# A change to a kernel

A Trainium2 kernel in Tile. Each change is traced through the code before it is run; then its result is given, and at the end why.

## The reference

~~~python
import jax, jax.numpy as jnp
from jax import lax
import numpy as np
D_MODEL = 2048
BATCH = 1
SEQ = 128
DEPTH = 1
DEC_BATCH = 1
DEC_SEQ = 512
PAST_LEN = 128
GRID_W = 64
N_HEADS = 8
QK_NOPE_DIM = 128
ROPE_DIM = 64
V_DIM = 128
KV_RANK = 256
ATTN_W = N_HEADS * V_DIM
CONV_W = D_MODEL - ATTN_W
CONV_K = 3
Q_COLS = N_HEADS * (QK_NOPE_DIM + ROPE_DIM)
IN_COLS = Q_COLS + KV_RANK + ROPE_DIM + 3 * CONV_W
D_FF = -(-8 * D_MODEL // (3 * 256)) * 256
Q_BLOCK = 128
ROPE_THETA = 10000.0
EPS = 1e-6
kernel_name = "hybrid_mla_shortconv_diffusion_step"
def _rms_norm(x, g):
    xf = x.astype(jnp.float32)
    y = xf * lax.rsqrt(jnp.mean(xf * xf, axis=-1, keepdims=True) + EPS)
    return (y * g.astype(jnp.float32)).astype(x.dtype)
def _axial_rope(length):
    rows = length // GRID_W
    row = jnp.repeat(jnp.arange(rows, dtype=jnp.float32), GRID_W)
    col = jnp.tile(jnp.arange(GRID_W, dtype=jnp.float32), rows)
    n_freq = ROPE_DIM // 4
    inv = ROPE_THETA ** (-jnp.arange(n_freq, dtype=jnp.float32) / n_freq)
    ang = jnp.concatenate([row[:, None] * inv, col[:, None] * inv], axis=-1)
    return jnp.cos(ang), jnp.sin(ang)
def _apply_rope(x, cos, sin):
    xf = x.astype(jnp.float32)
    x1, x2 = xf[..., :ROPE_DIM // 2], xf[..., ROPE_DIM // 2:]
    return jnp.concatenate([x1 * cos - x2 * sin, x2 * cos + x1 * sin], axis=-1).astype(x.dtype)
def _decompress(ckv, w_uk, w_uv):
    return (jnp.einsum('blr,rhd->blhd', ckv, w_uk),
            jnp.einsum('blr,rhd->blhd', ckv, w_uv))
def _attention(q_nope, q_rope, k_nope, k_rope, v):
    b, lq, h, _ = q_nope.shape
    nb = lq // Q_BLOCK
    scale = (QK_NOPE_DIM + ROPE_DIM) ** -0.5
    qn = q_nope.reshape(b, nb, Q_BLOCK, h, QK_NOPE_DIM).transpose(1, 0, 2, 3, 4)
    qr = q_rope.reshape(b, nb, Q_BLOCK, h, ROPE_DIM).transpose(1, 0, 2, 3, 4)
    def block(args):
        qn_b, qr_b = args
        s = (jnp.einsum('bqhd,bkhd->bhqk', qn_b, k_nope)
             + jnp.einsum('bqhr,bkr->bhqk', qr_b, k_rope))
        p = jax.nn.softmax(s.astype(jnp.float32) * scale, axis=-1).astype(v.dtype)
        return jnp.einsum('bhqk,bkhd->bqhd', p, v)
    o = lax.map(block, (qn, qr))
    return o.transpose(1, 0, 2, 3, 4).reshape(b, lq, h * V_DIM)
def _short_conv(bg, cg, u, w):
    z = cg * u
    zp = jnp.pad(z, ((0, 0), (1, 1), (0, 0)))
    y = zp[:, :-2] * w[0] + zp[:, 1:-1] * w[1] + zp[:, 2:] * w[2]
    return bg * y
def _layer(x, mod, rope, ctx_ckv, ctx_kr, w_in, g_kv, w_uk, w_uv, w_conv,
           g_attn_out, g_conv_out, w_out, g_norm1, g_norm2, w_gate_up, w_down):
    b, l, _ = x.shape
    shift1, scale1, gate1, shift2, scale2, gate2 = jnp.split(mod, 6, axis=-1)
    h = _rms_norm(x, g_norm1) * (1 + scale1) + shift1
    proj = h @ w_in
    o1 = Q_COLS
    o2 = o1 + KV_RANK
    o3 = o2 + ROPE_DIM
    q, ckv, kr, bg, cg, u = jnp.split(proj, [o1, o2, o3, o3 + CONV_W, o3 + 2 * CONV_W], axis=-1)
    ckv = _rms_norm(ckv, g_kv)
    q = q.reshape(b, l, N_HEADS, QK_NOPE_DIM + ROPE_DIM)
    q_nope, q_rope = q[..., :QK_NOPE_DIM], q[..., QK_NOPE_DIM:]
    k_nope, v = _decompress(ckv, w_uk, w_uv)
    if rope is None:
        k_rope = kr
    else:
        cos, sin = rope
        q_rope = _apply_rope(q_rope, cos[None, :, None, :], sin[None, :, None, :])
        kr_lat = _apply_rope(kr, cos[None], sin[None])
        ck_nope, cv = _decompress(ctx_ckv, w_uk, w_uv)
        k_nope = jnp.concatenate([ck_nope, k_nope], axis=1)
        v = jnp.concatenate([cv, v], axis=1)
        k_rope = jnp.concatenate([ctx_kr, kr_lat], axis=1)
    attn = _attention(q_nope, q_rope, k_nope, k_rope, v)
    conv = _short_conv(bg, cg, u, w_conv)
    mixed = jnp.concatenate([_rms_norm(attn, g_attn_out), _rms_norm(conv, g_conv_out)], axis=-1) @ w_out
    x = x + gate1 * mixed
    h2 = _rms_norm(x, g_norm2) * (1 + scale2) + shift2
    gte, up = jnp.split(h2 @ w_gate_up, 2, axis=-1)
    x = x + gate2 * ((jax.nn.silu(gte) * up) @ w_down)
    return x, ckv, kr
def setup_inputs(seed: int = 0) -> dict:
    key = jax.random.key(seed)
    ks = jax.random.split(key, 24)
    f32 = jnp.float32
    def nrm(k, shape, s=1.0):
        return jax.random.normal(k, shape, f32) * s
    def gain(k, shape):
        return 1.0 + 0.05 * jax.random.normal(k, shape, f32)
    return {
        'x_prompt': nrm(ks[0], (BATCH, SEQ, D_MODEL)),
        'x_sample': nrm(ks[1], (DEC_BATCH, DEC_SEQ, D_MODEL)),
        'cache_ckv': nrm(ks[2], (DEC_BATCH, DEPTH, PAST_LEN, KV_RANK)),
        'cache_krope': nrm(ks[3], (DEC_BATCH, DEPTH, PAST_LEN, ROPE_DIM)),
        'c': nrm(ks[4], (DEC_BATCH, D_MODEL)),
        'c_ctx': nrm(ks[5], (D_MODEL,)),
        'w_ada': nrm(ks[6], (DEPTH, D_MODEL, 6 * D_MODEL), 0.5 * D_MODEL ** -0.5),
        'b_ada': nrm(ks[7], (DEPTH, 6 * D_MODEL), 0.02),
        'g_norm1': gain(ks[8], (DEPTH, D_MODEL)),
        'w_in': nrm(ks[9], (DEPTH, D_MODEL, IN_COLS), D_MODEL ** -0.5),
        'g_kv': gain(ks[10], (DEPTH, KV_RANK)),
        'w_uk': nrm(ks[11], (DEPTH, KV_RANK, N_HEADS, QK_NOPE_DIM), KV_RANK ** -0.5),
        'w_uv': nrm(ks[12], (DEPTH, KV_RANK, N_HEADS, V_DIM), KV_RANK ** -0.5),
        'w_conv': nrm(ks[13], (DEPTH, CONV_K, CONV_W), CONV_K ** -0.5),
        'g_attn_out': gain(ks[14], (DEPTH, ATTN_W)),
        'g_conv_out': gain(ks[15], (DEPTH, CONV_W)),
        'w_out': nrm(ks[16], (DEPTH, D_MODEL, D_MODEL), D_MODEL ** -0.5),
        'g_norm2': gain(ks[17], (DEPTH, D_MODEL)),
        'w_gate_up': nrm(ks[18], (DEPTH, D_MODEL, 2 * D_FF), D_MODEL ** -0.5),
        'w_down': nrm(ks[19], (DEPTH, D_FF, D_MODEL), D_FF ** -0.5),
        'g_final': gain(ks[20], (D_MODEL,)),
    }
def reference(x_prompt, x_sample, cache_ckv, cache_krope, c, c_ctx, w_ada, b_ada, g_norm1,
              w_in, g_kv, w_uk, w_uv, w_conv, g_attn_out, g_conv_out, w_out, g_norm2,
              w_gate_up, w_down, g_final):
    rope = _axial_rope(x_sample.shape[1])
    xp, xs = x_prompt, x_sample
    new_ckv, new_kr = [], []
    for l in range(DEPTH):
        mod_ctx = (jax.nn.silu(c_ctx) @ w_ada[l] + b_ada[l])[None, None, :]
        mod_lat = (jax.nn.silu(c) @ w_ada[l] + b_ada[l])[:, None, :]
        ws = (w_in[l], g_kv[l], w_uk[l], w_uv[l], w_conv[l], g_attn_out[l], g_conv_out[l],
              w_out[l], g_norm1[l], g_norm2[l], w_gate_up[l], w_down[l])
        xp, ckv_l, kr_l = _layer(xp, mod_ctx, None, None, None, *ws)
        new_ckv.append(ckv_l)
        new_kr.append(kr_l)
        xs, _, _ = _layer(xs, mod_lat, rope, cache_ckv[:, l], cache_krope[:, l], *ws)
    y_prompt = _rms_norm(xp, g_final)
    y_sample = _rms_norm(xs, g_final)
    new_ckv_arr = jnp.stack(new_ckv, axis=1)
    new_kr_arr = jnp.stack(new_kr, axis=1)
    return (y_prompt, y_sample, new_ckv_arr, new_kr_arr)
_drawn_inputs = setup_inputs
def setup_inputs(seed=0):
    import zlib
    import numpy as np
    out = dict(_drawn_inputs(seed))
    spreads = {}
    factors = {'cache_krope': 3.351, 'g_attn_out': 5.654, 'g_conv_out': 5.62, 'g_norm2': 4.099}
    for name, (base, spread) in spreads.items():
        noise = np.random.default_rng([zlib.crc32(name.encode()), seed]).standard_normal(out[name].shape)
        drawn = base * np.exp(spread * noise) if base else spread * noise
        out[name] = __import__('jax').numpy.asarray(drawn.astype(out[name].dtype))
    for name, factor in factors.items():
        out[name] = (out[name] * factor).astype(out[name].dtype)
    return out
~~~

## The kernel

This version passes the check below.

~~~python
from contextlib import ExitStack
import numpy as np
import concourse.bacc as bacc
import concourse.bass as bass
import concourse.tile as tile
from concourse import mybir
from concourse.bass_utils import run_bass_kernel_spmd
F32 = mybir.dt.float32
F32R = mybir.dt.float32r
AF = mybir.ActivationFunctionType
ALU = mybir.AluOpType
AX = mybir.AxisListType
P = 128
D = 2048
KT = D // P
NH = 8
NOPE = 128
ROPE = 64
KVR = 256
CW = 1024
DFF = 5632
NMID = DFF // P
CHUNK = 4
NCH = NMID // CHUNK
S = 512
C = 128
QK = NOPE + ROPE
SCALE = QK ** -0.5
EPS = 1e-6
GRID_W = 64
NR, NT = 54, 6
NEARLY = 8
GROUPS = [[0]] + [[k, k + 1] for k in range(1, 15, 2)] + [[15]]
RATES = (1.25, 0.0, 1.0, 1.0, 1.6)
LAG = 1
_OFF = {}
_n = 0
for _name, _w in (("bada", 2 * 96), ("g1", 2 * KT), ("g2", 2 * KT), ("gkv", 2),
                  ("gattn", 8), ("gconv", 8), ("gfin", KT), ("wconv", 24), ("ident", P),
                  ("ctx", 2 * P), ("ctxkr", P), ("sel", 4)):
    _OFF[_name] = (_n, _n + _w)
    _n += _w
NCONST = _n
def build(nc, a):
    with tile.TileContext(nc) as tc, ExitStack() as es:
        pool = es.enter_context(tc.tile_pool(name="sb", bufs=1))
        psum = es.enter_context(tc.tile_pool(name="ps", bufs=1, space=bass.MemoryType.PSUM))
        _emit(nc, tc, pool, psum, a)
class _Halves:
    def __init__(self, t0, t1):
        self.t = (t0, t1)
    def __getitem__(self, key):
        return self.t[key[1]][key[0], key[2]]
def _emit(nc, tc, pool, psum, a):
    V, A, T, G = nc.vector, nc.scalar, nc.tensor, nc.gpsimd
    def R(dtype=F32, shape=(P, 2, 320), name="r"):
        return pool.tile(list(shape), dtype, name=name, tag="R", bufs=NR)
    def T1(dtype=F32, shape=(P, 2, 320), name="t1"):
        return pool.tile(list(shape), dtype, name=name, tag="T1", bufs=NT)
    def T2(dtype=F32, shape=(P, 2, 320), name="t2"):
        return pool.tile(list(shape), dtype, name=name, tag="T2", bufs=NT)
    def tagged(tag, shape, bufs, dtype=F32):
        return pool.tile(list(shape), dtype, name=tag, tag=tag, bufs=bufs)
    def small(shape, name, bufs=2):
        return tagged(name, shape, bufs)
    def psA():
        return psum.tile([P, 2, 512], F32, name="psA", tag="psA", bufs=2)
    def psB():
        return psum.tile([P, 512], F32, name="psB", tag="psB", bufs=4)
    def sam(t):
        return t[:, :, 0:256]
    def pro(t):
        return t[:, :, 256:320]
    def row(t):
        return t[:, :, 0:320]
    def two(ap, n):
        return ap.rearrange("p (j n) -> p j n", j=2)
    PARTS = ((0, sam), (1, pro))
    def last_of(engine):
        return next(i for i in reversed(nc.cur_bb.bb.instructions) if i.engine == engine.engine)
    class after:
        def __init__(self, *ins):
            self.c = [tc.issue_after(i) for i in ins]
        def __enter__(self):
            for c in self.c:
                c.__enter__()
        def __exit__(self, *e):
            for c in self.c:
                c.__exit__(*e)
    def split(hi, lo, src):
        A.copy(hi, src)
        return V.tensor_tensor(lo, src, hi.bitcast(F32), op=ALU.subtract)
    def split_mul(hi, lo, src, s):
        A.mul(hi, src, s)
        V.scalar_tensor_tensor(lo, src, s, hi.bitcast(F32), op0=ALU.mult, op1=ALU.subtract)
    def load(src, shape):
        raw = tagged("wr", shape, 3)
        nc.sync.dma_start(raw, src)
        return raw
    def wsplit(raw):
        hi, lo = tagged("wh", raw.shape, 4, F32R), tagged("wl", raw.shape, 4, F32R)
        newest[V] = split(hi, lo, raw).ins
        background()
        return hi, lo
    def mm3(out, w, x, first, last, n=320, halves=(0, 1)):
        for i, (p, q) in enumerate(((0, 0), (0, 1), (1, 0))):
            for j in halves:
                newest[T] = T.matmul(out[:, j, 0:n], w[p], x[q][:, j, 0:n], start=first and i == 0, stop=last and i == 2).ins
    cc = pool.tile([P, KT, 2], F32, name="cc")
    nc.sync.dma_start(cc, a["cc"])
    const = pool.tile([P, NCONST], F32, name="const")
    def cst(name, *dims):
        lo, hi = _OFF[name]
        ap = const[:, lo:hi]
        if len(dims) == 2:
            ap = ap.rearrange("p (a b) -> p a b", a=dims[0])
        return ap
    ident = cst("ident")
    bada = cst("bada", 96, 2)
    ones = pool.tile([P, P], F32, name="ones")
    G.memset(ones, 1.0)
    eps = pool.tile([P, 1], F32, name="eps")
    G.memset(eps, EPS)
    sc = pool.tile([P, KT, 2], F32, name="sc")
    scp = R(F32, (P, KT, 32))
    G.memset(scp, 0.0)
    A.activation(sc, cc, AF.Silu)
    A.copy(scp[:, :, 0:2], sc)
    mod1 = pool.tile([P, KT, 2, 2], F32, name="mod1")
    mod2 = pool.tile([P, 64, 2], F32, name="mod2")
    def rstd(ssq, width, halves=(0, 1), out=None, wide=False):
        out = out or R()
        v, t = T2(), T1()
        pa = psA() if wide else None
        ps = {j: pa[:, j, 0:320] if wide else psB()[:, 0:320] for j in halves}
        for j in halves:
            T.matmul(ps[j], ones, ssq[:, j, :], start=True, stop=True)
        for j in halves:
            A.activation(t[:, j, :], ps[j], AF.Ln, bias=eps, scale=1.0 / width)
            V.tensor_scalar(v[:, j, :], ps[j], 1.0 / width, EPS, op0=ALU.mult, op1=ALU.add)
        hs = slice(halves[0], halves[-1] + 1)
        vv, tt, oo = v[:, hs, :], t[:, hs, :], out[:, hs, :]
        A.activation(oo, tt, AF.Exp, scale=-0.5)
        V.tensor_tensor(tt, oo, oo, op=ALU.mult)
        V.scalar_tensor_tensor(tt, tt, -0.5, vv, op0=ALU.mult, op1=ALU.mult)
        V.scalar_tensor_tensor(oo, tt, 1.5, oo, op0=ALU.add, op1=ALU.mult)
        return out
    def add_sq(acc, t, first, e=G):
        if first:
            A.activation(acc, t, AF.Square)
        else:
            q = T2()
            qv = q if len(t.shape) == 3 else q[:, 0, :]
            A.activation(qv, t, AF.Square)
            e.tensor_tensor(acc, acc, qv, op=ALU.add)
    def ada1(g):
        pb = psB()
        for q in range(4):
            w = load(a["ada1"][g, q], (P, 4, 256))
            for k in (0, 2):
                for j in range(4):
                    kk = k + j // 2
                    T.matmul(pb[32 * j:32 * j + 32, 0:P], scp[:, 4 * q + kk, :], w[:, kk, (j % 2) * P:(j % 2 + 1) * P],
                             start=q + k == 0, stop=q + k == 5)
        if g == 0:
            nc.sync.dma_start(const, a["const"])
        ev = small([P, 256], "ev", 1)
        A.copy(ev[:, 0:P], pb[:, 0:P])
        T.matmul(pb[:, 256:260], ev[:, 0:P], cst("sel"), start=True, stop=True)
        b = const[:, _OFF["bada"][0]:_OFF["bada"][0] + 64].rearrange("p (s k v) -> p k s v", s=2, v=2)[:, g]
        V.tensor_tensor(mod1[:, g], two(pb[:, 256:260], 2), b, op=ALU.add)
        V.scalar_tensor_tensor(mod1[:, g, 1], mod1[:, g, 1], 1.0, cst("g1", KT, 2)[:, g, :], op0=ALU.add, op1=ALU.mult)
    def ada2(b):
        acc = [tagged("acc", (P, 512), 2) for _ in range(2)]
        for q in range(8):
            w = tagged("aw", (P, 2, 512), 2)
            nc.sync.dma_start(w, a["ada2"][b, q])
            for kk in range(2):
                k = 2 * q + kk
                with after(newest[V]):
                    for v in range(2):
                        if k == 0:
                            V.tensor_scalar(acc[v], w[:, kk], sc[:, k, v:v + 1], None, op0=ALU.mult)
                        else:
                            V.scalar_tensor_tensor(acc[v], w[:, kk], sc[:, k, v:v + 1], acc[v],
                                                   op0=ALU.mult, op1=ALU.add)
                yield
        yield
        yield
        with after(newest[T]):
            pb = psB()
            for v in range(2):
                for j in range(4):
                    T.matmul(pb[32 * j:32 * j + 32, v * P:(v + 1) * P], ones[:, 0:32], acc[v][:, j * P:(j + 1) * P],
                             start=True, stop=True)
            ev = small([P, 256], "ev", 1)
            A.copy(ev, pb[:, 0:256])
        yield
        with after(newest[T]):
            for v in range(2):
                T.transpose(pb[:, 256 + v * P:256 + (v + 1) * P], ev[:, v * P:(v + 1) * P], ident)
            col = pb[:, 256:512].rearrange("p (v j x) -> p j v x", v=2, j=4)[:, :, :, 0]
            fs = slice(4 * b, 4 * b + 4)
            V.tensor_tensor(mod2[:, fs, :], col, bada[:, 32 + 4 * b:36 + 4 * b, :], op=ALU.add)
            if 8 <= b < 12:
                g = cst("g2", KT, 2)[:, 4 * (b - 8):4 * (b - 8) + 4, :]
                V.scalar_tensor_tensor(mod2[:, fs, :], mod2[:, fs, :], 1.0, g, op0=ALU.add, op1=ALU.mult)
    newest = {}
    def ada2_steps():
        prev = iter(())
        for b in (0, 1, 2, 3, 4, 8, 5, 9, 6, 10, 7, 11, 12, 13, 14, 15):
            gen = ada2(b)
            for _ in range(16):
                next(gen)
                next(prev, None)
                yield b
            prev = gen
        for _ in prev:
            yield b
    steps = ada2_steps()
    credit = [0.0, 0.0]
    def background(rate=None):
        credit[0] += credit[1]
        while credit[0] >= 1:
            credit[0] -= 1
            next(steps, None)
    def rest_of_background():
        for _ in steps:
            pass
    def modulate(xk, sh, sc_):
        hi, lo = R(F32R, (P, 2, 322)), R(F32R, (P, 2, 322))
        for v, f in PARTS:
            split_mul(f(hi), f(lo), f(xk), sc_[:, v:v + 1])
        split(hi[:, :, 320:322], lo[:, :, 320:322], sh.unsqueeze(2).broadcast_to([P, 2, 2]))
        return hi, lo
    def scaled(ps, r, out=None):
        t, c2 = out or T1(), small([P, 2], "c2", 4)
        if isinstance(ps, _Halves):
            for j in range(2):
                V.tensor_tensor(t[:, j, :], ps[:, j, 0:320], r[:, j, :], op=ALU.mult)
                V.tensor_copy(c2[:, j:j + 1], ps[:, j, 320:321])
        else:
            V.tensor_tensor(t, row(ps), r, op=ALU.mult)
            V.tensor_copy(c2, ps[:, :, 320])
        return t, c2
    def finish(ps, r, out=None):
        t, c2 = scaled(ps, r)
        o = R() if out is None else None
        for v, f in PARTS:
            A.activation(f(o) if out is None else out[v], f(t), AF.Identity, bias=c2[:, v:v + 1])
        return o
    hs = []
    part = [None] * NEARLY
    ssq = R()
    ada1(0)
    for gi, ks in enumerate(GROUPS):
        ws = {}
        for k in ks:
            x = T1()
            nc.sync.dma_start(x, a["x"][k])
            raw = tagged("aw", (P, NEARLY, P), 2)
            nc.sync.dma_start(raw, a["w_early"][k])
            hs.append(modulate(x, mod1[:, k, 0], mod1[:, k, 1]))
            add_sq(ssq, x, k == 0)
            for i in range(2):
                ws[k, i] = wsplit(raw[:, 4 * i:4 * i + 4, :])
        if gi + 1 < len(GROUPS):
            for k in GROUPS[gi + 1]:
                ada1(k)
        for m in range(NEARLY):
            ps = psA()
            for k in ks:
                mm3(ps, [t[:, m % 4, :] for t in ws[k, m // 4]], hs[k], k == ks[0], k == ks[-1], 322)
            if gi == 0:
                part[m] = R(F32, (P, 2, 322))
                V.tensor_copy(part[m], ps[:, :, 0:322])
            else:
                V.tensor_tensor(part[m], ps[:, :, 0:322], part[m], op=ALU.add)
    r1 = rstd(ssq, D)
    cos, sin = R(F32, (P, 2, 256)), R(F32, (P, 2, 256))
    nc.sync.dma_start(cos, a["rope"][0])
    nc.sync.dma_start(sin, a["rope"][1])
    def rope(p):
        o, t = R(), T2(F32, (P, 2, 256))
        V.tensor_tensor(sam(o), sam(p), cos, op=ALU.mult)
        for q in range(4):
            i, o_ = 32 * q, 32 * (q ^ 1)
            V.tensor_tensor(t[o_:o_ + 32], sam(p)[i:i + 32], sin[i:i + 32], op=ALU.mult)
        V.tensor_tensor(sam(o), sam(o), t, op=ALU.add)
        A.copy(pro(o), pro(p))
        return o
    ckv_h, ckv_l = [R(F32R, (P, 640)) for _ in range(2)], [R(F32R, (P, 640)) for _ in range(2)]
    ckvp = pool.tile([P, 2, C], F32, name="ckvp")
    kr_h, kr_l = R(F32R, (P, 640)), R(F32R, (P, 640))
    krp = [pool.tile([P, C], F32, name=f"krp{i}") for i in range(2)]
    qr, qn = [], []
    def early_ckv():
        ps = [finish(part[i], r1) for i in range(2)]
        q = R()
        add_sq(q, ps[0], True)
        add_sq(q, ps[1], False, V)
        rk = rstd(q, KVR)
        ctx = cst("ctx", 2, P)
        for i in range(2):
            n = T1()
            V.scalar_tensor_tensor(n, ps[i], cst("gkv")[:, i:i + 1], rk, op0=ALU.mult, op1=ALU.mult)
            split(ckv_h[i][:, 0:128], ckv_l[i][:, 0:128], ctx[:, i, :])
            split(two(ckv_h[i][:, 128:640], 256), two(ckv_l[i][:, 128:640], 256), sam(n))
            A.copy(two(ckvp[:, i, :], 64), pro(n))
        nc.scalar.dma_start(a["o_ckv"], ckvp)
    def early_kr():
        ko = rope(finish(part[2], r1))
        split(kr_h[:, 0:128], kr_l[:, 0:128], cst("ctxkr"))
        split(two(kr_h[:, 128:640], 256), two(kr_l[:, 128:640], 256), sam(ko))
        for i in range(2):
            G.memset(krp[i], 0.0)
            A.copy(two(krp[i][64 * i:64 * i + 64, :], 64), pro(ko)[64 * i:64 * i + 64])
        nc.scalar.dma_start(a["o_kr"], krp[0][0:64, :])
    def early_qr():
        qr.append(rope(finish(part[3 + len(qr)], r1)))
    def early_qn():
        qn.append(finish(part[7], r1))
    early = [early_ckv, early_kr, early_qr, early_qr, early_qr, early_qr, early_qn]
    def proj(w, xs, pieces=(0, 1), n=320):
        ps = psA()
        for i in pieces:
            raw = load(w[i], (P, 8, P))
            for kk in range(8):
                if kk % 4 == 0:
                    ws = wsplit(raw[:, kk:kk + 4, :])
                mm3(ps, [t[:, kk % 4, :] for t in ws], xs[8 * (i - pieces[0]) + kk], i == pieces[0] and kk == 0,
                    i == pieces[-1] and kk == 7, n)
        return ps
    def seq(t):
        return two(t[:, 0:S], 256), two(t[:, S:640], 64)
    credit[1] = RATES[0]
    wcv = cst("wconv", 8, 3)
    conv = []
    cssq = R()
    for c in range(8):
        z, y = T2(F32, (P, 640)), T2(F32, (P, 640))
        finish(proj(a["w_rest"][3 * c], hs, n=322), r1, seq(z))
        t, c2 = scaled(proj(a["w_rest"][3 * c + 1], hs, n=322), r1)
        for v, f in PARTS:
            V.scalar_tensor_tensor(seq(z)[v], f(t), c2[:, v:v + 1], seq(z)[v], op0=ALU.add, op1=ALU.mult)
        A.mul(y, z, wcv[:, c, 1:2])
        for lo, hi in ((0, S), (S, 640)):
            V.scalar_tensor_tensor(y[:, lo + 1:hi], z[:, lo:hi - 1], wcv[:, c, 0:1], y[:, lo + 1:hi],
                                   op0=ALU.mult, op1=ALU.add)
            V.scalar_tensor_tensor(y[:, lo:hi - 1], z[:, lo + 1:hi], wcv[:, c, 2:3], y[:, lo:hi - 1],
                                   op0=ALU.mult, op1=ALU.add)
        t, c2 = scaled(proj(a["w_rest"][3 * c + 2], hs, n=322), r1, R())
        for v, f in PARTS:
            V.scalar_tensor_tensor(f(t), f(t), c2[:, v:v + 1], seq(y)[v], op0=ALU.add, op1=ALU.mult)
        conv.append(t)
        if early:
            early.pop(0)()
        add_sq(cssq, t, c == 0)
    for h in range(1, NH):
        qn.append(finish(proj(a["w_rest"][23 + h], hs, n=322), r1))
    del hs
    def kv_pair(pr):
        raw = load(a["w_kv"][pr], (P, 2, 2, 256))
        uk, uv = wsplit(raw[:, 0]), wsplit(raw[:, 1])
        def keys(e):
            cs = slice(e * P, (e + 1) * P)
            ps = psA()
            for r in range(2):
                mm3(ps, [t[:, r, cs] for t in uk], (two(ckv_h[r], 320), two(ckv_l[r], 320)), r == 0, r == 1)
            kh, kl = R(F32R), R(F32R)
            split(kh, kl, row(ps))
            pb = psB()
            for r in range(2):
                T.matmul(pb[:, 0:C], raw[:, 0, r, cs], ckvp[:, r, :], start=r == 0, stop=r == 1)
            kp = small([P, C], "kp")
            A.copy(kp, pb[:, 0:C])
            return kh, kl, kp
        vh, vl = [R(F32R, (P, 5, P)) for _ in range(2)], [R(F32R, (P, 5, P)) for _ in range(2)]
        for t0 in (0, 2, 4):
            n = min(2, 5 - t0)
            pb = psB()
            pv = pb.rearrange("p (t e d) -> p t e d", t=2, e=2)
            for t in range(t0, t0 + n):
                out = pb[:, (t - t0) * 256:(t - t0 + 1) * 256]
                ts = slice(t * P, (t + 1) * P)
                for r in range(2):
                    T.matmul(out, ckv_h[r][:, ts], uv[0][:, r, :], start=r == 0, stop=False)
                    T.matmul(out, ckv_h[r][:, ts], uv[1][:, r, :], start=False, stop=False)
                    T.matmul(out, ckv_l[r][:, ts], uv[0][:, r, :], start=False, stop=r == 1)
            for e in range(2):
                split(vh[e][:, t0:t0 + n, :], vl[e][:, t0:t0 + n, :], pv[:, 0:n, e, :])
        pb = psB()
        for r in range(2):
            T.matmul(pb[:, 0:256], ckvp[:, r, :], raw[:, 1, r, :], start=r == 0, stop=r == 1)
        vp = small([P, 256], "vp")
        A.copy(vp, pb[:, 0:256])
        qp = small([P, C], "qrp")
        A.mul(two(qp, 64), pro(qr[pr]), SCALE)
        return keys, [(vh[e], vl[e], vp[:, e * P:(e + 1) * P]) for e in range(2)], qp
    def q_split(h):
        pr, e = h // 2, h % 2
        qh, ql, qs = R(F32R, (P, S)), R(F32R, (P, S)), R(F32R, (P, S))
        split_mul(two(qh, 256), two(ql, 256), sam(qn[h]), SCALE)
        a0, b0 = 64 * e, 64 * (1 - e)
        split_mul(two(qs[a0:a0 + 64, :], 256), two(qs[b0:b0 + 64, :], 256), sam(qr[pr])[a0:a0 + 64], SCALE)
        qp = small([P, C], "qnp")
        A.mul(two(qp, 64), pro(qn[h]), SCALE)
        return qh, ql, qs, qp
    anchor = []
    def softmax(s, p):
        nm, sm = small([P, 1], "nm", 4), small([P, 1], "sm", 4)
        i = V.tensor_reduce(nm, s, axis=AX.XY if len(s.shape) == 3 else AX.X, op=ALU.max, negate=True)
        anchor[:] = [A.activation(p, s, AF.Exp, bias=nm, accum_out=sm).ins, i.ins]
        V.reciprocal(sm, sm)
        V.tensor_scalar(p, p, sm, None, op0=ALU.mult)
    attn = []
    assq = R()
    def scores(h, k, q, qrp, j):
        kh, kl, kp = k
        qh, ql, qs, qnp = q
        out = []
        for t in (2 * j, 2 * j + 1):
            ts = slice(t * P, (t + 1) * P)
            ps = psA()
            for i, (st, mv) in enumerate(((qh, kh), (qh, kl), (ql, kh), (qs, two(kr_h, 320)), (qs, two(kr_l, 320)))):
                for i2 in range(2):
                    T.matmul(ps[:, i2, 0:320], st[:, ts], mv[:, i2, :], start=i == 0, stop=i == 4)
            p = T1()
            softmax(row(ps), p)
            out.append(p.rearrange("p a b -> p (a b)"))
        if j:
            pb = psB()
            T.matmul(pb[:, 0:C], qnp, kp, start=True, stop=False)
            T.matmul(pb[:, 0:C], qrp, krp[h % 2], start=False, stop=True)
            p = small([P, C], "pp")
            softmax(pb[:, 0:C], p)
            out.append(p)
        return out
    def values(h, v, j, p):
        vh, vl, vp = v
        if j == 0:
            attn.append(R())
        o = attn[h]
        po = psB()
        for k0 in (0, 2, 4):
            n = min(2, 5 - k0)
            pb = psB()
            for k in range(n):
                for t in range(2):
                    T.transpose(pb[:, k * 256 + t * P:k * 256 + (t + 1) * P], p[t][:, (k0 + k) * P:(k0 + k + 1) * P], ident)
            ph, pl = T2(F32R, (P, 2, 256)), T2(F32R, (P, 2, 256))
            split(ph[:, 0:n, :], pl[:, 0:n, :], two(pb, 256)[:, 0:n, :])
            for k in range(n):
                for i, (st, mv) in enumerate(((vh, ph), (vh, pl), (vl, ph))):
                    T.matmul(po[:, 0:256], st[:, k0 + k, :], mv[:, k, :], start=k0 + k == 0 and i == 0,
                             stop=k0 + k == 4 and i == 2)
        A.copy(o[:, j, 0:256], po[:, 0:256])
        if j:
            pb = psB()
            T.transpose(pb[:, 0:C], p[2], ident)
            pt = small([P, C], "pt")
            A.copy(pt, pb[:, 0:C])
            T.matmul(pb[:, 256:256 + C], vp, pt, start=True, stop=True)
            A.copy(pro(o), two(pb[:, 256:256 + C], 64))
            add_sq(assq, o, h == 0)
    def gains(ts, g):
        res = []
        for i, t in enumerate(ts):
            hl = R(F32R), R(F32R)
            split_mul(*hl, t, g[:, i:i + 1])
            res.append(hl)
        return res
    credit[1] = RATES[1]
    kv = kv_pair(0)
    k = kv[0](0)
    with after(last_of(A), last_of(V)):
        q = q_split(0)
    late = []
    todo = []
    for h in range(NH):
        for j in range(2):
            if len(todo) >= LAG:
                values(*todo.pop(0))
            p = scores(h, k, q, kv[2], j)
            todo.append((h, kv[1][h % 2], j, p))
            if h == 5 and j == 1:
                late = list(anchor)
            if j == 0 and h + 1 < NH:
                with after(*anchor):
                    kv2 = kv_pair(h // 2 + 1) if h % 2 else kv
                    k2, q2 = kv2[0]((h + 1) % 2), q_split(h + 1)
        if h + 1 < NH:
            kv, k, q = kv2, k2, q2
    while todo:
        values(*todo.pop(0))
    def add_gated(ps, r, m):
        t = T1()
        V.tensor_tensor(t, row(ps), r, op=ALU.mult)
        for v, f in PARTS:
            V.scalar_tensor_tensor(f(x1[m]), f(t), mod2[:, m, v:v + 1], f(x1[m]), op0=ALU.mult, op1=ALU.add)
    x1 = []
    credit[1] = RATES[2]
    with after(*late):
        rc = rstd(cssq, CW)
        ns = gains(conv, cst("gconv"))
        del conv
        for m in range(KT):
            ps = proj(a["w_out"][m], ns, (0,))
            x1.append(R())
            nc.sync.dma_start(x1[m], a["x"][m])
            add_gated(ps, rc, m)
    with after(last_of(A), last_of(V)):
        ns = gains(attn, cst("gattn"))
    del attn
    ra = rstd(assq, CW)
    ssq = R()
    hs = []
    ps2, raw2, ws2 = [], [], []
    def first_two(k):
        if k == 0:
            ps2.extend(_Halves(psB(), psB()) for _ in range(2))
        if k % 8 == 0:
            raw2[:] = [load(a["w_gu"][m, k // 8], (P, 8, P)) for m in range(2)]
        if k % 4 == 0:
            ws2[:] = [wsplit(t[:, k % 8:k % 8 + 4, :]) for t in raw2]
        for m in range(2):
            mm3(ps2[m], [w[:, k % 4, :] for w in ws2[m]], hs[k], k == 0, k == KT - 1, 322)
    credit[1] = RATES[3]
    for m in range(KT):
        add_gated(proj(a["w_out"][m], ns, (1,)), ra, m)
        add_sq(ssq, x1[m], m == 0, G if m < KT - 2 else V)
        hs.append(modulate(x1[m], mod2[:, 16 + m, :], mod2[:, 32 + m, :]))
        if m >= 8:
            first_two(m - 8)
    for k in range(8, KT):
        first_two(k)
    del ns
    r2 = rstd(ssq, D, wide=True)
    def gate(ps, r=None):
        s = R()
        if r is None:
            A.activation(s, row(ps), AF.Silu)
        else:
            t, c2 = scaled(ps, r)
            for v, f in PARTS:
                A.activation(f(s), f(t), AF.Silu, bias=c2[:, v:v + 1])
        return s
    def up(s, ps, r=None):
        if r is None:
            V.tensor_tensor(s, row(ps), s, op=ALU.mult)
        else:
            t, c2 = scaled(ps, r)
            for v, f in PARTS:
                V.scalar_tensor_tensor(f(s), f(t), c2[:, v:v + 1], f(s), op0=ALU.add, op1=ALU.mult)
        hl = T1(F32R), T2(F32R)
        split(*hl, s)
        return hl
    for k in range(KT):
        xr, h = T1(), T2()
        V.tensor_tensor(xr, x1[k], r2, op=ALU.mult)
        for v, f in PARTS:
            A.activation(f(h), f(xr), AF.Identity, bias=mod2[:, 16 + k, v:v + 1], scale=mod2[:, 32 + k, v:v + 1])
        hs[k] = R(F32R), R(F32R)
        split(*hs[k], h)
    credit[1] = RATES[4]
    mids = [up(gate(ps2[0], r2), ps2[1], r2)]
    del ps2
    def mid(m):
        s = gate(proj(a["w_gu"][2 * m], hs))
        return up(s, proj(a["w_gu"][2 * m + 1], hs))
    def add_down(ps, m, js):
        for v, cs in ((0, slice(0, 256)), (1, slice(256, 320))):
            V.scalar_tensor_tensor(x1[m][:, js, cs], ps[:, :, cs], mod2[:, 48 + m, v:v + 1], x1[m][:, js, cs],
                                   op0=ALU.mult, op1=ALU.add)
    def down(c, mids, mps):
        for mp in mps:
            raw = load(a["w_down"][c, mp], (P, 2, CHUNK, P))
            for e in range(2):
                ps = psA()
                ws = wsplit(raw[:, e])
                for kk in range(CHUNK):
                    mm3(ps, [t[:, kk, :] for t in ws], mids[kk], kk == 0, kk == CHUNK - 1)
                add_down(ps, 2 * mp + e, slice(0, 2))
    for c in range(NCH):
        if c > 0:
            mids = [mid(CHUNK * c)]
            rest_of_background()
            down(c - 1, prev, range(8))
        mids += [mid(CHUNK * c + i) for i in range(1, CHUNK)]
        prev = mids
    ws = []
    for mp in range(8):
        raw = load(a["w_down"][NCH - 1, mp], (P, 2, CHUNK, P))
        for e in range(2):
            hl = [t.rearrange("p a b -> p (a b)")[:, 0:512].rearrange("p (k m) -> p k m", m=P) for t in hs[2 * mp + e]]
            split(*hl, raw[:, e])
            ws.append(hl)
    fssq, rf = R(), R()
    def out_y(m, j):
        o = R(F32, (P, 320), "o")
        V.scalar_tensor_tensor(o, x1[m][:, j, :], cst("gfin")[:, m:m + 1], rf[:, j, :], op0=ALU.mult, op1=ALU.mult)
        nc.sync.dma_start(a["o_y"][m, j], o)
    for j in range(2):
        for m in range(KT):
            pb = psB().unsqueeze(1)
            for kk in range(CHUNK):
                for i, (p, q) in enumerate(((0, 0), (0, 1), (1, 0))):
                    T.matmul(pb[:, 0, 0:320], ws[m][p][:, kk, :], mids[kk][q][:, j, :],
                             start=kk + i == 0, stop=kk == CHUNK - 1 and i == 2)
            add_down(pb, m, slice(j, j + 1))
            add_sq(fssq[:, j, :], x1[m][:, j, :], m == 0, V)
            if j:
                out_y(m, 0)
        rstd(fssq, D, (j,), rf)
    for m in range(KT):
        out_y(m, 1)
def _cols(w, m):
    return np.ascontiguousarray(w.reshape(2, 8, P, m, P).transpose(3, 0, 2, 1, 4))
def _feat(v):
    return v.reshape(-1, P).T
def _select():
    s = np.zeros((P, 4), np.float32)
    for j in range(4):
        for v in range(2):
            s[32 * j + v, 2 * (j % 2) + v] = 1.0
    return s
def _tables():
    rows = S // GRID_W
    row = np.repeat(np.arange(rows, dtype=np.float32), GRID_W)
    col = np.tile(np.arange(GRID_W, dtype=np.float32), rows)
    nf = ROPE // 4
    inv = np.float32(10000.0) ** (-np.arange(nf, dtype=np.float32) / np.float32(nf))
    ang = np.concatenate([row[:, None] * inv, col[:, None] * inv], axis=-1).astype(np.float32)
    cos, sin = np.cos(ang).T, np.sin(ang).T
    return np.ascontiguousarray(np.stack([np.concatenate([cos] * 4), np.concatenate([sin, -sin] * 2)])
                                .reshape(2, P, 2, 256).astype(np.float32))
def _arrays(i):
    i = {k: np.asarray(v) for k, v in i.items()}
    d = {}
    xs, xp = i["x_sample"][0], i["x_prompt"][0]
    x = np.concatenate([xs[:256], xp[:64], xs[256:], xp[64:]])
    d["x"] = np.ascontiguousarray(x.T.reshape(KT, P, 2, 320))
    dup = lambda v: np.repeat(_feat(v)[:, :, None], 2, axis=2).reshape(P, -1)
    ctxT = i["cache_ckv"][0, 0].T
    krT = i["cache_krope"][0, 0].T
    d["const"] = np.ascontiguousarray(np.concatenate([
        dup(i["b_ada"][0]), dup(i["g_norm1"][0]), dup(i["g_norm2"][0]),
        _feat(i["g_kv"][0]), _feat(i["g_attn_out"][0]), _feat(i["g_conv_out"][0]), _feat(i["g_final"]),
        i["w_conv"][0].T.reshape(8, P, 3).transpose(1, 0, 2).reshape(P, -1),
        np.eye(P, dtype=np.float32),
        ctxT.reshape(2, P, P).transpose(1, 0, 2).reshape(P, -1),
        np.concatenate([krT, krT]),
        _select(),
    ], axis=1))
    d["cc"] = np.ascontiguousarray(np.stack([_feat(i["c"][0]), _feat(i["c_ctx"])], axis=2))
    wa = i["w_ada"][0]
    d["ada1"] = np.ascontiguousarray(wa[:, :2 * D].reshape(4, 4, P, 2, KT, P).transpose(4, 0, 2, 1, 3, 5)
                                     .reshape(KT, 4, P, 4, 256))
    d["ada2"] = np.ascontiguousarray(wa[:, 2 * D:].reshape(8, 2, P, 16, 512).transpose(3, 0, 2, 1, 4))
    w = i["w_in"][0]
    o1 = NH * QK
    o2 = o1 + KVR
    o3 = o2 + ROPE
    heads = w[:, :o1].reshape(D, NH, QK)
    kr = w[:, o2:o3]
    early = np.concatenate([w[:, o1:o2], kr, kr, heads[:, :, NOPE:].reshape(D, -1), heads[:, :NEARLY - 7, :NOPE].reshape(D, -1)], axis=1)
    d["w_early"] = np.ascontiguousarray(early.reshape(KT, P, NEARLY, P))
    bg, cg, u = (w[:, o3 + n * CW:o3 + (n + 1) * CW].reshape(D, 8, P) for n in range(3))
    trip = np.stack([u, cg, bg], axis=2).reshape(D, -1)
    d["w_rest"] = _cols(np.concatenate([trip, heads[:, NEARLY - 7:, :NOPE].reshape(D, -1)], axis=1), 39 - NEARLY)
    uk, uv = i["w_uk"][0].reshape(2, P, 4, 256), i["w_uv"][0].reshape(2, P, 4, 256)
    d["w_kv"] = np.ascontiguousarray(np.stack([uk, uv]).transpose(3, 2, 0, 1, 4))
    wo = i["w_out"][0]
    d["w_out"] = _cols(np.concatenate([wo[CW:], wo[:CW]]), KT)
    gu = i["w_gate_up"][0].reshape(D, 2, NMID, P).transpose(0, 2, 1, 3).reshape(D, -1)
    d["w_gu"] = _cols(gu, 2 * NMID)
    d["w_down"] = np.ascontiguousarray(i["w_down"][0].reshape(NCH, CHUNK, P, 8, 2, P).transpose(0, 3, 2, 4, 1, 5))
    d["rope"] = _tables()
    return d
_OUTS = {"o_y": (KT, 2, P, 320), "o_ckv": (P, 2, C), "o_kr": (ROPE, C)}
def kernel(**inputs):
    arrays = _arrays(inputs)
    nc = bacc.Bacc("TRN2", target_bir_lowering=False, num_devices=1, dynamic_dma_scratch_size=1024)
    aps = {n: nc.dram_tensor(n, v.shape, F32, kind="ExternalInput").ap() for n, v in arrays.items()}
    for n, s in _OUTS.items():
        aps[n] = nc.dram_tensor(n, s, F32, kind="ExternalOutput").ap()
    build(nc, aps)
    res = run_bass_kernel_spmd(nc, [arrays], core_ids=[0]).results[0]
    y = res["o_y"].transpose(0, 2, 1, 3).reshape(D, 2, 320)
    ys = np.ascontiguousarray(y[:, :, :256].reshape(D, S).T)[None]
    yp = np.ascontiguousarray(y[:, :, 256:].reshape(D, C).T)[None]
    ckv = np.ascontiguousarray(res["o_ckv"].transpose(2, 1, 0).reshape(C, KVR))[None, None]
    kr = np.ascontiguousarray(res["o_kr"].T)[None, None]
    return yp, ys, ckv, kr
~~~

## The check

Each version is built for the chip and then run in the instruction-level simulator with its race detector on. The run must end, and the outputs must be finite and agree with the reference within bounds. A version can fail by a data race, a semaphore race, a deadlock, NaN or inf, wrong values, a read of memory that it has not written, or a refusal by the build. The simulator fills memory that was never written with NaN and refuses most reads of bytes that still belong to an earlier tile. Tile gives a tile its slot at its first write; tiles of one tag take their slots in the order in which the code first writes them, while other ready work may be reordered; a deadlock over slots is found when the kernel is built.

## Change 1, to the kernel above

~~~diff
--- before.py
+++ after.py
@@ -31,7 +31,7 @@
 NR, NT = 54, 6
 NEARLY = 8
 GROUPS = [[0]] + [[k, k + 1] for k in range(1, 15, 2)] + [[15]]
-RATES = (1.25, 0.0, 1.0, 1.0, 1.6)
+RATES = (1.25, 0.0, 1.0, 0.6, 1.6)
 LAG = 1
 _OFF = {}
 _n = 0
@@ -42,7 +42,7 @@
     _n += _w
 NCONST = _n
 def build(nc, a):
-    with tile.TileContext(nc) as tc, ExitStack() as es:
+    with tile.TileContext(nc, schedule_with_timeline_sim=True) as tc, ExitStack() as es:
         pool = es.enter_context(tc.tile_pool(name="sb", bufs=1))
         psum = es.enter_context(tc.tile_pool(name="ps", bufs=1, space=bass.MemoryType.PSUM))
         _emit(nc, tc, pool, psum, a)
@@ -106,8 +106,12 @@
         for i, (p, q) in enumerate(((0, 0), (0, 1), (1, 0))):
             for j in halves:
                 newest[T] = T.matmul(out[:, j, 0:n], w[p], x[q][:, j, 0:n], start=first and i == 0, stop=last and i == 2).ins
+    def fetch(dst, src):
+        with after(newest[nc.sync]):
+            newest[nc.sync] = nc.sync.dma_start(dst, src).ins
+    newest = {}
     cc = pool.tile([P, KT, 2], F32, name="cc")
-    nc.sync.dma_start(cc, a["cc"])
+    newest[nc.sync] = nc.sync.dma_start(cc, a["cc"]).ins
     const = pool.tile([P, NCONST], F32, name="const")
     def cst(name, *dims):
         lo, hi = _OFF[name]
@@ -156,14 +160,20 @@
     def ada1(g):
         pb = psB()
         for q in range(4):
-            w = load(a["ada1"][g, q], (P, 4, 256))
-            for k in (0, 2):
+            if q % 2:
+                ws = [T2(F32, (P, 2, 256)) for _ in range(2)]
+                for i in range(2):
+                    fetch(ws[i], a["ada1"][g, q, :, 2 * i:2 * i + 2])
+            else:
+                w = tagged("wr", (P, 4, 256), 3)
+                fetch(w, a["ada1"][g, q])
+                ws = [w[:, 0:2], w[:, 2:4]]
+            for i in range(2):
                 for j in range(4):
-                    kk = k + j // 2
-                    T.matmul(pb[32 * j:32 * j + 32, 0:P], scp[:, 4 * q + kk, :], w[:, kk, (j % 2) * P:(j % 2 + 1) * P],
-                             start=q + k == 0, stop=q + k == 5)
+                    T.matmul(pb[32 * j:32 * j + 32, 0:P], scp[:, 4 * q + 2 * i + j // 2, :],
+                             ws[i][:, j // 2, (j % 2) * P:(j % 2 + 1) * P], start=q + i == 0, stop=q + i == 4)
         if g == 0:
-            nc.sync.dma_start(const, a["const"])
+            fetch(const, a["const"])
         ev = small([P, 256], "ev", 1)
         A.copy(ev[:, 0:P], pb[:, 0:P])
         T.matmul(pb[:, 256:260], ev[:, 0:P], cst("sel"), start=True, stop=True)
@@ -205,7 +215,6 @@
             if 8 <= b < 12:
                 g = cst("g2", KT, 2)[:, 4 * (b - 8):4 * (b - 8) + 4, :]
                 V.scalar_tensor_tensor(mod2[:, fs, :], mod2[:, fs, :], 1.0, g, op0=ALU.add, op1=ALU.mult)
-    newest = {}
     def ada2_steps():
         prev = iter(())
         for b in (0, 1, 2, 3, 4, 8, 5, 9, 6, 10, 7, 11, 12, 13, 14, 15):
@@ -257,9 +266,9 @@
         ws = {}
         for k in ks:
             x = T1()
-            nc.sync.dma_start(x, a["x"][k])
+            fetch(x, a["x"][k])
             raw = tagged("aw", (P, NEARLY, P), 2)
-            nc.sync.dma_start(raw, a["w_early"][k])
+            fetch(raw, a["w_early"][k])
             hs.append(modulate(x, mod1[:, k, 0], mod1[:, k, 1]))
             add_sq(ssq, x, k == 0)
             for i in range(2):
@@ -359,6 +368,7 @@
     for h in range(1, NH):
         qn.append(finish(proj(a["w_rest"][23 + h], hs, n=322), r1))
     del hs
+    rc = rstd(cssq, CW, out=cssq)
     def kv_pair(pr):
         raw = load(a["w_kv"][pr], (P, 2, 2, 256))
         uk, uv = wsplit(raw[:, 0]), wsplit(raw[:, 1])
@@ -465,9 +475,9 @@
             add_sq(assq, o, h == 0)
     def gains(ts, g):
         res = []
-        for i, t in enumerate(ts):
+        while ts:
             hl = R(F32R), R(F32R)
-            split_mul(*hl, t, g[:, i:i + 1])
+            split_mul(*hl, ts.pop(0), g[:, len(res):len(res) + 1])
             res.append(hl)
         return res
     credit[1] = RATES[1]
@@ -479,11 +489,11 @@
     todo = []
     for h in range(NH):
         for j in range(2):
-            if len(todo) >= LAG:
-                values(*todo.pop(0))
             p = scores(h, k, q, kv[2], j)
             todo.append((h, kv[1][h % 2], j, p))
-            if h == 5 and j == 1:
+            if len(todo) > LAG:
+                values(*todo.pop(0))
+            if h == 5 and j == 0:
                 late = list(anchor)
             if j == 0 and h + 1 < NH:
                 with after(*anchor):
@@ -501,7 +511,6 @@
     x1 = []
     credit[1] = RATES[2]
     with after(*late):
-        rc = rstd(cssq, CW)
         ns = gains(conv, cst("gconv"))
         del conv
         for m in range(KT):
@@ -512,7 +521,7 @@
     with after(last_of(A), last_of(V)):
         ns = gains(attn, cst("gattn"))
     del attn
-    ra = rstd(assq, CW)
+    ra = rstd(assq, CW, out=assq)
     ssq = R()
     hs = []
     ps2, raw2, ws2 = [], [], []
@@ -555,23 +564,16 @@
         hl = T1(F32R), T2(F32R)
         split(*hl, s)
         return hl
-    for k in range(KT):
-        xr, h = T1(), T2()
-        V.tensor_tensor(xr, x1[k], r2, op=ALU.mult)
-        for v, f in PARTS:
-            A.activation(f(h), f(xr), AF.Identity, bias=mod2[:, 16 + k, v:v + 1], scale=mod2[:, 32 + k, v:v + 1])
-        hs[k] = R(F32R), R(F32R)
-        split(*hs[k], h)
     credit[1] = RATES[4]
     mids = [up(gate(ps2[0], r2), ps2[1], r2)]
     del ps2
-    def mid(m):
-        s = gate(proj(a["w_gu"][2 * m], hs))
-        return up(s, proj(a["w_gu"][2 * m + 1], hs))
-    def add_down(ps, m, js):
-        for v, cs in ((0, slice(0, 256)), (1, slice(256, 320))):
-            V.scalar_tensor_tensor(x1[m][:, js, cs], ps[:, :, cs], mod2[:, 48 + m, v:v + 1], x1[m][:, js, cs],
-                                   op0=ALU.mult, op1=ALU.add)
+    def mid(m, r=None):
+        n = 320 if r is None else 322
+        s = gate(proj(a["w_gu"][2 * m], hs, n=n), r)
+        return up(s, proj(a["w_gu"][2 * m + 1], hs, n=n), r)
+    def add_down(ps, m):
+        for v, f in PARTS:
+            V.scalar_tensor_tensor(f(x1[m]), f(ps), mod2[:, 48 + m, v:v + 1], f(x1[m]), op0=ALU.mult, op1=ALU.add)
     def down(c, mids, mps):
         for mp in mps:
             raw = load(a["w_down"][c, mp], (P, 2, CHUNK, P))
@@ -580,11 +582,22 @@
                 ws = wsplit(raw[:, e])
                 for kk in range(CHUNK):
                     mm3(ps, [t[:, kk, :] for t in ws], mids[kk], kk == 0, kk == CHUNK - 1)
-                add_down(ps, 2 * mp + e, slice(0, 2))
-    for c in range(NCH):
-        if c > 0:
+                add_down(ps, 2 * mp + e)
+    mids += [mid(i, r2) for i in range(1, CHUNK)]
+    prev, mids = mids, [mid(CHUNK, r2)]
+    rest_of_background()
+    for mp in range(8):
+        for k in (2 * mp, 2 * mp + 1):
+            xr, h = T1(), T2()
+            V.tensor_tensor(xr, x1[k], r2, op=ALU.mult)
+            for v, f in PARTS:
+                A.activation(f(h), f(xr), AF.Identity, bias=mod2[:, 16 + k, v:v + 1], scale=mod2[:, 32 + k, v:v + 1])
+            hs[k] = R(F32R), R(F32R)
+            split(*hs[k], h)
+        down(0, prev, (mp,))
+    for c in range(1, NCH):
+        if c > 1:
             mids = [mid(CHUNK * c)]
-            rest_of_background()
             down(c - 1, prev, range(8))
         mids += [mid(CHUNK * c + i) for i in range(1, CHUNK)]
         prev = mids
@@ -595,25 +608,60 @@
             hl = [t.rearrange("p a b -> p (a b)")[:, 0:512].rearrange("p (k m) -> p k m", m=P) for t in hs[2 * mp + e]]
             split(*hl, raw[:, e])
             ws.append(hl)
-    fssq, rf = R(), R()
-    def out_y(m, j):
-        o = R(F32, (P, 320), "o")
-        V.scalar_tensor_tensor(o, x1[m][:, j, :], cst("gfin")[:, m:m + 1], rf[:, j, :], op0=ALU.mult, op1=ALU.mult)
-        nc.sync.dma_start(a["o_y"][m, j], o)
-    for j in range(2):
+    def rstd_tokens(ssq, n):
+        ps, c = psB(), n // P
+        v, t, y = (small([P, 3], s)[:, 0:c] for s in ("rv", "rt", "ry"))
+        col = ps[:, n:n + c]
+        for i in range(c):
+            T.matmul(col[:, i:i + 1], ssq[:, i * P:(i + 1) * P], ones[:, 0:1], start=True, stop=True)
+        A.activation(t, col, AF.Sqrt, bias=eps, scale=1.0 / D)
+        V.tensor_scalar(v, col, 1.0 / D, EPS, op0=ALU.mult, op1=ALU.add)
+        V.reciprocal(y, t)
+        V.tensor_tensor(t, y, y, op=ALU.mult)
+        V.scalar_tensor_tensor(t, t, -0.5, v, op0=ALU.mult, op1=ALU.mult)
+        V.scalar_tensor_tensor(y, t, 1.5, y, op0=ALU.add, op1=ALU.mult)
+        for i in range(c):
+            T.matmul(ps[:, i * P:(i + 1) * P], y[:, i:i + 1].broadcast_to([P, P]), ident, start=True, stop=True)
+        return ps[:, 0:n]
+    def out_y(ms, cs, n, off, rf):
+        o = R(F32, (P, len(ms), n), "o")
+        for i, m in enumerate(ms):
+            V.scalar_tensor_tensor(two(o[:, i], n // 2), x1[m][:, :, cs], cst("gfin")[:, m:m + 1], two(rf, n // 2),
+                                   op0=ALU.mult, op1=ALU.mult)
+        nc.sync.dma_start(a["o_y"][:, ms[0]:ms[-1] + 1, off:off + n], o)
+    rf = None
+    for c0, c1, off in ((128, 320, 0), (0, 128, 384)):
+        n = 2 * (c1 - c0)
+        fssq = R(F32, (P, n))
         for m in range(KT):
-            pb = psB().unsqueeze(1)
+            pb = psB()
             for kk in range(CHUNK):
                 for i, (p, q) in enumerate(((0, 0), (0, 1), (1, 0))):
-                    T.matmul(pb[:, 0, 0:320], ws[m][p][:, kk, :], mids[kk][q][:, j, :],
+                    T.matmul(two(pb[:, 0:n], n // 2), ws[m][p][:, kk, :], mids[kk][q][:, :, c0:c1],
                              start=kk + i == 0, stop=kk == CHUNK - 1 and i == 2)
-            add_down(pb, m, slice(j, j + 1))
-            add_sq(fssq[:, j, :], x1[m][:, j, :], m == 0, V)
-            if j:
-                out_y(m, 0)
-        rstd(fssq, D, (j,), rf)
-    for m in range(KT):
-        out_y(m, 1)
+            newest[T] = last_of(T)
+            for v, lo, hi in ((0, c0, min(c1, 256)), (1, 256, c1)):
+                if lo < hi:
+                    xo = x1[m][:, :, lo:hi]
+                    V.scalar_tensor_tensor(xo, two(pb[:, 0:n], n // 2)[:, :, lo - c0:hi - c0], mod2[:, 48 + m, v:v + 1], xo,
+                                           op0=ALU.mult, op1=ALU.add)
+            sq = two(fssq if m == 0 else T2(F32, (P, n)), n // 2)
+            A.activation(sq, x1[m][:, :, c0:c1], AF.Square)
+            newest[V] = last_of(V)
+            if m:
+                e = V if m > KT - 3 else G
+                e.tensor_tensor(two(fssq, n // 2), two(fssq, n // 2), sq, op=ALU.add)
+            if off and m == 2:
+                with after(newest[T]):
+                    rf = rstd_tokens(last, 384)
+            if off and m >= 4:
+                with after(newest[V]):
+                    for i in range((m - 4) * 4 // 3, (m - 3) * 4 // 3):
+                        out_y([i], slice(128, 320), 384, 0, rf)
+        last = fssq
+    rf = rstd_tokens(last, 256)
+    for ms in ([0], [1], [2, 3], [4, 5], [6, 7], [8, 9], [10, 11], [12, 13], [14], [15]):
+        out_y(ms, slice(0, 128), 256, 384, rf)
 def _cols(w, m):
     return np.ascontiguousarray(w.reshape(2, 8, P, m, P).transpose(3, 0, 2, 1, 4))
 def _feat(v):
@@ -677,7 +725,7 @@
     d["w_down"] = np.ascontiguousarray(i["w_down"][0].reshape(NCH, CHUNK, P, 8, 2, P).transpose(0, 3, 2, 4, 1, 5))
     d["rope"] = _tables()
     return d
-_OUTS = {"o_y": (KT, 2, P, 320), "o_ckv": (P, 2, C), "o_kr": (ROPE, C)}
+_OUTS = {"o_y": (P, KT, S + C), "o_ckv": (P, 2, C), "o_kr": (ROPE, C)}
 def kernel(**inputs):
     arrays = _arrays(inputs)
     nc = bacc.Bacc("TRN2", target_bir_lowering=False, num_devices=1, dynamic_dma_scratch_size=1024)
@@ -686,9 +734,10 @@
         aps[n] = nc.dram_tensor(n, s, F32, kind="ExternalOutput").ap()
     build(nc, aps)
     res = run_bass_kernel_spmd(nc, [arrays], core_ids=[0]).results[0]
-    y = res["o_y"].transpose(0, 2, 1, 3).reshape(D, 2, 320)
-    ys = np.ascontiguousarray(y[:, :, :256].reshape(D, S).T)[None]
-    yp = np.ascontiguousarray(y[:, :, 256:].reshape(D, C).T)[None]
+    y = res["o_y"].transpose(1, 0, 2).reshape(D, S + C)
+    a, b = y[:, :384].reshape(D, 2, 192), y[:, 384:].reshape(D, 2, P)
+    ys = np.ascontiguousarray(np.concatenate([b, a[:, :, :P]], axis=2).reshape(D, S).T)[None]
+    yp = np.ascontiguousarray(a[:, :, P:].reshape(D, C).T)[None]
     ckv = np.ascontiguousarray(res["o_ckv"].transpose(2, 1, 0).reshape(C, KVR))[None, None]
     kr = np.ascontiguousarray(res["o_kr"].T)[None, None]
     return yp, ys, ckv, kr
~~~

### Trace

1. Hunks, in order.
   - RATES[3] goes from 1.0 to 0.6. The TileContext takes a scheduling flag.
   - `fetch` chains sync DMAs through `newest[nc.sync]`, and `newest = {}` moves up.
   - `ada1` loads odd q into two T2 tiles and even q into `wr`.
   - `x` and `w_early` go through `fetch`.
   - `rc = rstd(cssq, CW, out=cssq)` moves before `kv_pair`. `ra` is also written in place.
   - `gains` pops its list.
   - `scores` now precedes `values`, and `late` is taken at j == 0.
   - Renormalising `hs` moves after mids 0..4 and interleaves with `down(0)`. `mid` gains `r`.
   - The tail has token chunks of 384 and 256, `rstd_tokens` (new tags rv, rt, ry), a new `o_y` layout and a new host decode.

2. `ada1`. `start=q + i == 0` holds only at q=0,i=0, and `stop=q + i == 4` only at q=3,i=1. The row of `scp` is 4q+2i+j//2, and `ws[i][:, j//2, ...]` is the matching row, whether it is the `w[:, 2:4]` view or the T2 tile filled from `2 * i:2 * i + 2`. Each j writes its own quadrant, so starts do not clear each other. At most two of these T2 tiles are needed together. Their readers are matmuls that need only `scp`, which is written earlier.

3. Can the `fetch` chain close a cycle? Each edge runs from an earlier DMA in code to a later one. The tiles a DMA waits for (T1, T2, aw, wr) are freed by earlier code. The first edge starts at the `cc` load, which sets `newest[nc.sync]` before any `fetch`. No cycle.

4. `rstd` in place. Both halves of `ssq` are read by the `ones` matmuls before `A.activation(oo, tt, AF.Exp...)` overwrites it, and `oo` depends on those matmuls through `tt`. `cssq` is complete after c=7. `assq` is complete after the last `values`. In `gains`, `len(res)` is 0..7, the old index.

5. Attention order. Now scores(n) runs, then values(n-1). T1 holds two p tiles of n-1 and two of n, four of 6. `pp`: scores(h,1) writes it, values(h,1) reads it after scores(h+1,0), and the next `pp` comes later; 2 bufs suffice. `vp`: kv_pair(2) at h=3 reuses the slot of pair 0, last read by values(1,1) at h=2. `kp` for h+1 reuses the slot of h-1, read in scores(h-1,1). `attn[h]` is appended in values(h,0), before values(h,1). An earlier `late` edge still points forward.

6. Does 0.6 starve `mod2`? The first phase has 31 projections × 4 wsplits × 1.25 = 155 steps. The conv half of w_out adds 16 × 2 = 32, giving 187. Position p in the ada2 order puts its psB matmuls at step 16(p+1)+3 and finishes at 16(p+1)+4. `modulate` at m=12..15 needs position 11 (b=11), finished at step 196. Before m=12 there are 26 projection wsplits plus 2 in `first_two`: 28 × 0.6 = 16.8, so step 203. For m=8..11, position 9 finishes at 164. In time.

7. `ps2` fills all four psB buffers from m=8. If position 11's psB came later in code, modulate(12) would wait on it while `ps2` waits for r2: a deadlock. Before that first write there are 18 projection calls: 10.8, so step 197, past 195 and 196. Close, but the evacuation is already emitted. Position 12's psB (step 211) lands at about the 40th call, 187+24, or just afterwards. Nothing that `ps2` needs reads its `mod2` block (48 on), and `rstd(..., wide=True)` uses psA. So it merely waits for `ps2` to be freed.

8. MLP start. Mids 0..4 read the old `hs`, 322 wide, with n=322, so `ps[:, :, 320]` is written. T1 before the loop: prev 4 plus mids 1 make 5, and `xr` is the sixth. T2 likewise with `h`. While mid(4, r2) runs, four are held plus gate's t and up's t; the output takes gate's slot after its Silu read. R: x1 16, old hs 32, r2 and ssq 1 each, s: about 51 of 54. New `hs[k]` tiles reuse old ones whose last reader was mid(4).

9. Does `down(0)` corrupt `x1` before it is normalised? Turn mp reads x1[2mp] and x1[2mp+1] into `xr`, then `down(0, prev, (mp,))` adds to exactly those two. All mids of the raw form precede it, and mod2[48..63] is emitted first. For c=1 the loop skips `down` and adds mids 5..7 with n=320 on the new hs. From c=2 it is as before.

10. Tail, pass 1: c0=128, n=384, so pb is viewed [P,2,192], 1536 bytes of one bank. v=0 covers 128..256 and v=1 covers 256..320. Pass 2: 0..128, and v=1 has lo 256 ≥ hi 128, so it is skipped. m=0 writes `fssq` directly by Square, so later adds read written bytes. Mids hold four T2 and four T1; `sq` has two T2 slots.

11. `rstd_tokens`. Column sums go to ps[:, 384:387], each a single matmul with start. The Trainium skill says a start clears bits across the bank but not data, so earlier columns survive. Lhs [128,128], rhs [128,1], out [128,1] is legal. The y updates are 1/sqrt and one Newton step. The broadcast matmul with `ident` gives out[m,n]=y[n], written to columns 0:384. Same-bank accesses of A and V are ordered by Tile. For n=256 col is 256:258. A stationary operand of step 0 is an element step within a partition; dim 0 stays one row. The page on TensorE names no bar for fp32, and the operand has a start plus step/count, so the encoding holds it.

12. `rf` stays in one psB while pass 2 rotates the other three. In `out_y` the vector op has x1 in SBUF and rf as its only PSUM tensor, which meets the skill's one-PSUM-input rule. m=4 emits 0, m=6 emits 2 and 3, m=15 emits 14 and 15: all sixteen once, from columns pass 2 does not touch. R: 32 + 16 + 2 fssq leave 4 for `o`; `o` at most 512 words fits 644.

13. Space. R 54×2592=139968; T1,T2 30720; wr 12288; wh,wl 16384; aw 8192; acc 4096; ev 1024; const 3328; cc, ones, eps, sc, mod1, mod2 1568; c2, nm, sm 384; ckvp, krp 2048; kp, qrp, qnp, pp, pt 5120; vp 2048. Sum 227168. The new tags add 6×32=192: 227360. Against 229376 less 1024 scratch, about 228,200, it fits with about 800 bytes.

14. Host: a is (D,2,192) with 128 sample then 64 prompt columns; b is the first 128 sample columns. Concatenating b with a[:, :, :P] restores 256 per half. Offsets 0..384 and 384..640 tile `o_y`.

15. The scheduler flag's effect lies outside the printed lines. No fault found. The riskiest access is psB around `ps2` at the slower rate, closed by step 197 against 196. Forecast: the version should pass, with residual risk in the new scheduling mode.

Verdict before the run: it passes the check (chance of passing: 82 in 100).

### Result

The version passed the check.

## Why change 1 passed

A near version gave wrong values:

~~~text
output 0 (1, 128, 2048): relative error 6.069e-01 (under 2e-2 is asked for); farthest at (0, 47, 1824): 0.9071018099784851 for -6.358648300170898
output 1 (1, 512, 2048): relative error 6.341e-01 (under 2e-2 is asked for); farthest at (0, 172, 839): 3.007002830505371 for -5.567601680755615
output 2 (1, 1, 128, 256): relative error 5.666e-07 (under 2e-2 is asked for); farthest at (0, 0, 73, 21): 0.32883360981941223 for 0.3288309872150421
output 3 (1, 1, 128, 64): relative error 5.682e-07 (under 2e-2 is asked for); farthest at (0, 0, 92, 27): -3.1404531002044678 for -3.140455961227417
~~~

From that version to this one:

~~~diff
--- before.py
+++ after.py
@@ -587,12 +587,13 @@
     prev, mids = mids, [mid(CHUNK, r2)]
     rest_of_background()
-    down(0, prev, range(8))
-    for k in range(KT):
-        xr, h = T1(), T2()
-        V.tensor_tensor(xr, x1[k], r2, op=ALU.mult)
-        for v, f in PARTS:
-            A.activation(f(h), f(xr), AF.Identity, bias=mod2[:, 16 + k, v:v + 1], scale=mod2[:, 32 + k, v:v + 1])
-        hs[k] = R(F32R), R(F32R)
-        split(*hs[k], h)
+    for mp in range(8):
+        for k in (2 * mp, 2 * mp + 1):
+            xr, h = T1(), T2()
+            V.tensor_tensor(xr, x1[k], r2, op=ALU.mult)
+            for v, f in PARTS:
+                A.activation(f(h), f(xr), AF.Identity, bias=mod2[:, 16 + k, v:v + 1], scale=mod2[:, 32 + k, v:v + 1])
+            hs[k] = R(F32R), R(F32R)
+            split(*hs[k], h)
+        down(0, prev, (mp,))
     for c in range(1, NCH):
         if c > 1:
~~~

The easiest place to break is where normalising `x1` meets adding into it. `add_down` updates `x1[m]` in place, while `V.tensor_tensor(xr, x1[k], r2, op=ALU.mult)` must read the value from before any MLP contribution, because `r2` was formed from that value and the reference computes `h2` once. Tile orders accesses as the code writes them, so code order decides which value is read.

In the passing loop, turn mp normalises k = 2mp and 2mp+1. Only then does `down(0, prev, (mp,))` add to exactly those two tiles (`add_down(ps, 2 * mp + e)`). All 16 tiles are therefore read first. `prev` and mid 4 come from the older `hs`.

The near version ran `down(0, prev, range(8))` before all 16 normalisations. Every new `hs[k]` then contained chunk 0's down-projection, and mids 5 to 43 were computed from it. These accesses are ordered, so no race appears, only finite wrong values: relative errors 6.069e-01 and 6.341e-01 on outputs 0 and 1. Outputs 2 and 3 agree to about 5.7e-07, because `o_ckv` and `o_kr` leave in `early_ckv` and `early_kr`, ahead of this code. The rule comes from the code and the reference.

On a chip. No chip run of this version is shown, and a pass in the simulator leaves that open.

The trace in hindsight. Step 9 decided it: it asked whether `down(0)` spoils `x1` before normalisation and closed it with the two-tile turn.

Step 7 is false in "18 projection calls": m = 0..8 makes 9 `proj` calls with 2 `wsplit` calls each, so 18 `wsplit` calls. Its 10.8 credits and step 197 hold only on entry to `first_two(0)`, which makes two more `wsplit` calls before its first matmul writes `ps2`: 20 calls, 12 credits, about step 199. Steps 195 and 196 for position 11 stand and still come first. The other counts recompute, including 227360 bytes with about 800 left.

Step 11 rested the broadcast operand on the absence of a bar, and step 15 left the scheduler flag to unseen code; the run settles both for the checker only. Step 15 ranked `psB` near `ps2` as riskiest, whereas the near version failed at step 9's place.

To carry over. When a change interleaves an in-place accumulation with a later pass that still needs the old value, check tile by tile that every read of the old value is written before the first add to that tile; dependency tracking keeps whatever order the code states.
